# A change to a kernel

A Trainium2 kernel in Tile for eight cores. Each change is traced through the code before it is run; then its result is given, and at the end why.

## The inputs

From the reference program:

~~~python
D_MODEL = 1024
BATCH = 1
SEQ = 256
DEPTH = 2
GROUP_WIDTH = D_MODEL // 4
N_GROUPS = 5
MIX_WIDTH = N_GROUPS * GROUP_WIDTH
POOL_WINDOWS = (2, 4, 8, 16)
POOL_CH = GROUP_WIDTH // len(POOL_WINDOWS)
CONV_WIDTH = 31
SHORT_CONV_WIDTH = 3
DIFF_HEADS = 4
DIFF_HEAD_DIM = GROUP_WIDTH // (2 * DIFF_HEADS)
MEM_HEADS = 4
MEM_HEAD_DIM = GROUP_WIDTH // MEM_HEADS
N_MEM = 256
Q_BLOCK = 128
PEER_HEADS = 8
PEER_N_KEYS = 128
PEER_N_EXPERTS = PEER_N_KEYS * PEER_N_KEYS
PEER_TOPK = 16
PEER_QUERY_DIM = 256
PEER_HALF = PEER_QUERY_DIM // 2
PEER_CHUNK = 128
EPS = 1e-6
IN_COLS = 10 * GROUP_WIDTH
IN_SPLITS = (GROUP_WIDTH, 3 * GROUP_WIDTH, 6 * GROUP_WIDTH, 9 * GROUP_WIDTH)
kernel_name = 'hybrid_parallel_groups_peer_encoder'
_drawn_inputs = setup_float32
def setup_float32(seed: int = 0) -> dict:
    key = jax.random.key(0)
    ks = jax.random.split(key, 24)
    f32 = jnp.float32
    nrm = lambda k, shape, sc: jax.random.normal(k, shape, f32) * sc
    gain = lambda k, shape: 1.0 + 0.02 * jax.random.normal(k, shape, f32)
    L = DEPTH
    return {
        'x': nrm(ks[0], (BATCH, SEQ, D_MODEL), 1.0),
        'mem': nrm(ks[1], (BATCH, N_MEM, D_MODEL), 1.0),
        'norm_mix': gain(ks[2], (L, D_MODEL)),
        'w_in': nrm(ks[3], (L, D_MODEL, IN_COLS), D_MODEL ** -0.5),
        'pool_w': nrm(ks[4], (L, len(POOL_WINDOWS), POOL_CH, POOL_CH), POOL_CH ** -0.5),
        'pool_scale': 1.0 + 0.1 * jax.random.normal(ks[5], (L, GROUP_WIDTH), f32),
        'conv_dw': nrm(ks[6], (L, CONV_WIDTH, GROUP_WIDTH), CONV_WIDTH ** -0.5),
        'conv_ln_g': gain(ks[7], (L, GROUP_WIDTH)),
        'conv_ln_b': nrm(ks[8], (L, GROUP_WIDTH), 0.02),
        'conv_pw': nrm(ks[9], (L, GROUP_WIDTH, GROUP_WIDTH), GROUP_WIDTH ** -0.5),
        'diff_qk_norm': gain(ks[10], (L, 2, DIFF_HEAD_DIM)),
        'diff_lambda': nrm(ks[11], (L, 4, DIFF_HEAD_DIM), 0.1),
        'diff_subln': gain(ks[12], (L, 2 * DIFF_HEAD_DIM)),
        'sconv_w': nrm(ks[13], (L, SHORT_CONV_WIDTH, GROUP_WIDTH), SHORT_CONV_WIDTH ** -0.5),
        'mem_norm': gain(ks[14], (L, D_MODEL)),
        'w_mem_kv': nrm(ks[15], (L, D_MODEL, 2 * GROUP_WIDTH), D_MODEL ** -0.5),
        'mem_qk_norm': gain(ks[16], (L, 2, MEM_HEAD_DIM)),
        'group_norm': gain(ks[17], (L, MIX_WIDTH)),
        'w_out': nrm(ks[18], (L, MIX_WIDTH, D_MODEL), MIX_WIDTH ** -0.5),
        'norm_ffn': gain(ks[19], (L, D_MODEL)),
        'peer_wq': nrm(ks[20], (L, D_MODEL, PEER_HEADS * PEER_QUERY_DIM), D_MODEL ** -0.5),
        'peer_subkeys': nrm(ks[21], (L, PEER_HEADS, 2, PEER_N_KEYS, PEER_HALF), PEER_HALF ** -0.5),
        'peer_u': nrm(ks[22], (L, PEER_N_EXPERTS, D_MODEL), D_MODEL ** -0.5),
        'peer_v': nrm(ks[23], (L, PEER_N_EXPERTS, D_MODEL), 0.1),
    }
def setup_float32(seed=0):
    import zlib
    import numpy as np
    out = dict(_drawn_inputs(seed))
    spreads = {}
    factors = {'conv_ln_g': 4.754,
     'conv_ln_b': 5.908,
     'diff_qk_norm': 3.719,
     'diff_subln': 6.019,
     'mem_norm': 4.048,
     'mem_qk_norm': 4.144,
     'group_norm': 2.714,
     'norm_ffn': 7.435}
    for name, (base, spread) in spreads.items():
        noise = np.random.default_rng([zlib.crc32(name.encode()), seed]).standard_normal(out[name].shape)
        drawn = base * np.exp(spread * noise) if base else spread * noise
        out[name] = __import__('jax').numpy.asarray(drawn.astype(out[name].dtype))
    for name, factor in factors.items():
        out[name] = (out[name] * factor).astype(out[name].dtype)
    return out
def setup_inputs():
    return {k: jnp.asarray(v).astype(jnp.bfloat16) for k, v in setup_float32(0).items()}
~~~

## The kernel

This version passes the check below. Parts that the changes do not touch are left out, as marked.

~~~python
import math
import numpy as np
import ml_dtypes
import concourse.bass as bass
from concourse import mybir
ALU = mybir.AluOpType
AF = mybir.ActivationFunctionType
AX = mybir.AxisListType
f32 = mybir.dt.float32
bf = mybir.dt.bfloat16
i32 = mybir.dt.int32
u32 = mybir.dt.uint32
u16 = mybir.dt.uint16
G8 = [list(range(8))]
EPS = 1e-6
T = 16
def input_shard_spec():
    A = ("core_a", "core_b", "hbm")
    return {
        "peer_u": (None, A, None),
        "peer_v": (None, A, None),
        "peer_wq": (None, None, A),
# ... lines 23 to 28 left out
    }
def core_table():
    t = np.zeros((8, 128, 8), np.float32)
    for c in range(8):
# ... lines 33 to 41 left out
    return t
def pool_table():
    t = np.arange(256)
    out = np.zeros((4, 128, 2, 256), np.float32)
    for g, w in enumerate((2, 4, 8, 16)):
        lo = np.clip(t - w // 2, 0, 256)
        hi = np.clip(t + w // 2, 0, 256)
        m = ((t[:, None] >= lo[None]) & (t[:, None] < hi[None])) / (hi - lo)[None]
        m = m - np.eye(256)
        out[g] = m.reshape(2, 128, 256).transpose(1, 0, 2)
    return out.astype(ml_dtypes.bfloat16)
def block_ones(n, half):
    t = np.zeros((n, 2), np.float32)
    t[:half, 0] = 1
    t[half:, 1] = 1
    return t
DUMP = None
def kernel(tc, ins, outs):
    nc = tc.nc
    V, S, Pl, PE = nc.vector, nc.scalar, nc.gpsimd, nc.tensor
# ... lines 62 to 68 left out
    ):
        def dump(name, ap):
            if DUMP is not None:
                DUMP(nc, name, ap)
# ... lines 73 to 75 left out
        def pm(shape, dt=f32, name="mm"):
            return PM.tile(shape, dt, name=name, tag="mm")
        def pa(shape, dt=f32, name="acc"):
            return PA.tile(shape, dt, name=name, tag="acc")
        ld = nc.sync.dma_start
        identf = C.tile([128, 128], f32, name="identf")
        V.memset(identf[:], 1.0)
        Pl.affine_select(out=identf[:], in_=identf[:], pattern=[[-1, 128]], compare_op=ALU.is_equal,
                         fill=0.0, base=0, channel_multiplier=1)
        ident = C.tile([128, 128], bf, name="ident")
        V.tensor_copy(out=ident[:], in_=identf[:])
        onesf = C.tile([128, 128], f32, name="onesf")
        V.memset(onesf[:], 1.0)
        iot = C.tile([128, 128, T], bf, name="iot")
        Pl.iota(iot[:], [[1, 128], [0, T]], base=0, channel_multiplier=0, allow_small_or_imprecise_dtypes=True)
        xt = W.tile([128, 2, 1024], bf, name="xt", tag="big1")
        ld(out=xt[:], in_=ins["x"][0].rearrange("(c p) d -> p c d", p=128))
        cst = C.tile([128, 8], f32, name="cst")
        ld(out=cst[:], in_=nc.inline_tensor(core_table(), name="core_table")[bass.ds(pid, 1)].rearrange("c p k -> p (c k)"))
        band = C.tile([128, 2, 256], bf, name="band")
        blk64 = C.tile([128, 2], f32, name="blk64")
        V.tensor_copy(out=blk64[:, 0:1], in_=cst[:, 7:8])
        V.tensor_scalar(out=blk64[:, 1:2], in0=cst[:, 7:8], scalar1=-1.0, scalar2=1.0, op0=ALU.mult, op1=ALU.add)
        blk32 = C.tile([64, 2], f32, name="blk32")
# ... lines 100 to 102 left out
        def load_mix(l):
            w = {}
            w_in = ins["w_in"][l].rearrange("(k p) n -> p k n", p=128)
            wA = C.tile([128, 8, 160], bf, name=f"wA{l}", tag="w_wA")
            wB = C.tile([128, 8, 320], bf, name=f"wB{l}", tag="w_wB")
# ... lines 108 to 117 left out
            prm = C.tile([40, 128], bf, name=f"prm{l}", tag="w_prm")
# ... lines 119 to 141 left out
            pc = C.tile([128, 40], f32, name=f"pc{l}")
            V.tensor_copy(out=pc[:], in_=pp[:])
            w["pc"] = pc
            G = C.tile([128, 4], f32, name=f"G{l}")
# ... lines 146 to 148 left out
            cw = C.tile([34, 32], bf, name=f"cw{l}", tag="w_cw")
# ... lines 150 to 153 left out
            taps = C.tile([32, 34], f32, name=f"taps{l}")
            V.tensor_copy(out=taps[:], in_=cp[:])
            diag = C.tile([32, 31, 32], bf, name=f"diag{l}", tag="w_diag")
# ... lines 157 to 159 left out
            pw = C.tile([64, 32], bf, name=f"plw{l}", tag="w_plw")
            ld(out=pw[:], in_=ins["pool_w"][l, bass.ds(hd, 1), :, bass.ds(sd * 32, 32)].rearrange("g c d -> (g c) d"))
            w["plw"] = pw
            cpw = C.tile([128, 2, 256], bf, name=f"cpw{l}", tag="w_cpw")
            lg(out=cpw[:], in_=ins["conv_pw"][l].rearrange("(j p) d -> p j d", p=128))
            w["cpw"] = cpw
            lp = C.tile([128, 4, 32], bf, name=f"lp{l}", tag="w_lp")
            lg(out=lp[:], in_=ins["diff_lambda"][l:l + 1].partition_broadcast(128).rearrange("p o a b -> p (o a) b"))
            lm = C.tile([128, 2, 32], f32, name=f"lm{l}", tag="w_lm")
            V.tensor_tensor(out=lm[:], in0=lp[:, 0::2, :], in1=lp[:, 1::2, :], op=ALU.mult)
            ls = C.tile([128, 4], f32, name=f"ls{l}")
# ... lines 171 to 173 left out
            lam = C.tile([128, 1], f32, name=f"lam{l}")
            V.scalar_tensor_tensor(out=lam[:], in0=ls[:, 2:3], scalar=li, in1=ls[:, 3:4], op0=ALU.add, op1=ALU.subtract)
            w["lam"], w["li"] = lam, li
            sl = C.tile([128, 1], f32, name=f"sl{l}")
# ... lines 178 to 180 left out
            sg = C.tile([128, 2], f32, name=f"sg{l}")
# ... lines 182 to 185 left out
            woA = C.tile([128, 4, 2, 128], bf, name=f"woA{l}", tag="w_woA")
            woP = C.tile([64, 8, 2, 128], bf, name=f"woP{l}", tag="w_woP")
            woC = C.tile([128, 2, 128], bf, name=f"woC{l}", tag="w_woC")
# ... lines 189 to 197 left out
        def load_mem(l, w):
            wk = C.tile([128, 8, 128], bf, name=f"wkv{l}", tag="w_wkv")
            src = ins["w_mem_kv"][l].rearrange("(k p) n -> p k n", p=128)
            ld(out=wk[:, :, 0:64], in_=src[:, :, bass.ds(hd * 64, 64)])
            ld(out=wk[:, :, 64:128], in_=src[:, :, bass.ds(hd * 64 + 256, 64)])
            wh = C.tile([128, 2, 8, 128], bf, name=f"wkh{l}", tag="w_wkh")
            for k in range(8):
                g = w["pc"][:, 32 + k:33 + k]
                V.tensor_scalar(out=wh[:, 0, k], in0=wk[:, k], scalar1=g, scalar2=None, op0=ALU.mult)
                V.scalar_tensor_tensor(out=wh[:, 1, k], in0=wk[:, k], scalar=g, in1=wh[:, 0, k], op0=ALU.mult, op1=ALU.subtract)
            w["wkv"] = wh
        def load_route(l, w):
            wq = C.tile([128, 8, 256], bf, name=f"wq{l}")
            lg = nc.gpsimd.dma_start if l == 0 else ld
            lg(out=wq[:], in_=ins["peer_wq"][l].rearrange("(k p) n -> p k n", p=128))
            sk = C.tile([128, 2, 128], bf, name=f"sk{l}")
            lg(out=sk[:], in_=ins["peer_subkeys"][l, 0].rearrange("j k c -> k j c"))
            sp = pm([128, 2, 128], bf)
            for j in range(2):
                PE.transpose(sp[:, j], sk[:, j], ident[:])
            skT = C.tile([128, 2, 128], f32, name=f"skT{l}")
            S.copy(out=skT[:], in_=sp[:])
            w["wq"], w["skT"] = wq, skT
        uT = C.tile([128, 8, 2048], bf, name="uT")
        def load_u(l):
            for q in range(4):
                nc.sync.dma_start_transpose(out=uT[:, :, q * 512:(q + 1) * 512], in_=ins["peer_u"][l, q * 512:(q + 1) * 512, :])
        vt = C.tile([128, 16, 1024], bf, name="vt")
        def load_v(l, q0, q1, gate):
            v = ins["peer_v"][l].rearrange("(e p) d -> p e d", p=128)
            for q in range(q0, q1):
                V.tensor_copy(out=vt[0:1, 2 * q, 0:1], in_=gate)
                ld(out=vt[:, 2 * q:2 * q + 2], in_=v[:, 2 * q:2 * q + 2])
        def rsqrt(dst, src, shape, tag, iters=2):
            y = D.tile(shape, f32, name=tag + "y", tag=tag + "y")
            t = D.tile(shape, f32, name=tag + "t", tag=tag + "t")
            V.tensor_scalar(out=y[:].bitcast(i32), in0=src.bitcast(i32), scalar1=-0.5, scalar2=1597463007.0,
                            op0=ALU.mult, op1=ALU.add)
            for i in range(iters):
                V.scalar_tensor_tensor(out=t[:], in0=y[:], scalar=-0.5, in1=y[:], op0=ALU.mult, op1=ALU.mult)
                V.tensor_tensor(out=t[:], in0=t[:], in1=src, op=ALU.mult)
                V.scalar_tensor_tensor(out=(dst if i == iters - 1 else y[:]), in0=t[:], scalar=1.5, in1=y[:],
                                       op0=ALU.add, op1=ALU.mult)
        def rcol_of(ss, tag):
            r = D.tile([128, 2], f32, name=tag + "r", tag=tag + "r")
            rsqrt(r[:], ss, [128, 2], tag + "q")
            return r
        def rrow_of(r, tag, dt):
            dg = D.tile([128, 2, 128], f32, name="dg", tag="dg")
            ps = pm([128, 2, 128])
            for c in range(2):
                V.tensor_scalar(out=dg[:, c], in0=identf[:], scalar1=r[:, c:c + 1], scalar2=None, op0=ALU.mult)
                PE.matmul(ps[:, c], lhsT=onesf[:], rhs=dg[:, c], start=True, stop=True)
            row = D.tile([128, 256], dt, name=tag + "row", tag=tag + "row")
            S.copy(out=row[:], in_=ps[:].rearrange("p c t -> p (c t)"))
            return row
        w0 = load_mix(0)
        ld(out=band[:], in_=nc.inline_tensor(pool_table(), name="pool_table")[bass.ds(hd, 1)].rearrange("g p c t -> p (g c) t"))
        mt = W.tile([128, 2, 1024], bf, name="mt", tag="big2")
        nc.scalar.dma_start(out=mt[:], in_=ins["mem"][0].rearrange("(c p) d -> p c d", p=128))
        xs0 = W.tile([128, 2, 128], bf, name="xs0")
# ... lines 259 to 261 left out
        ss0 = C.tile([128, 4], f32, name="ss0")
        junk = W.tile([128, 1024], bf, name="junk", tag="oa")
        for c in range(2):
            S.activation(out=junk[:], in_=xt[:, c], func=AF.Square, scale=1.0 / 32, accum_out=ss0[:, c:c + 1])
        V.tensor_scalar(out=ss0[:, 0:2], in0=ss0[:, 0:2], scalar1=EPS, scalar2=None, op0=ALU.add)
        xall = D.tile([128, 8, 516], bf, name="xall", tag="xall")
# ... lines 268 to 278 left out
        xres = C.tile([128, 2, 128], f32, name="xres")
        V.tensor_copy(out=xres[:], in_=xs0[:])
        for c in range(2):
            S.activation(out=junk[:], in_=mt[:, c], func=AF.Square, scale=1.0 / 32, accum_out=ss0[:, 2 + c:3 + c])
        V.tensor_scalar(out=ss0[:, 2:4], in0=ss0[:, 2:4], scalar1=EPS, scalar2=None, op0=ALU.add)
        memT = C.tile([128, 8, 256], bf, name="memT")
# ... lines 285 to 291 left out
        rm = C.tile([128, 2], f32, name="rmem")
        V.tensor_copy(out=rm[:], in_=rmem[:])
        bias = C.tile([128, 256], f32, name="bias")
        Pl.iota(bias[:], [[-1, 256]], base=0, channel_multiplier=1, allow_small_or_imprecise_dtypes=True)
        V.tensor_scalar(out=bias[:], in0=bias[:], scalar1=cst[:, 0:1], scalar2=None, op0=ALU.add)
        S.activation(out=bias[:], in_=bias[:], func=AF.Abs)
        V.tensor_scalar(out=bias[:], in0=bias[:], scalar1=cst[:, 1:2], scalar2=None, op0=ALU.mult)
        kT = C.tile([128, 256], f32, name="kT")
        hpad = C.tile([32, 286], bf, name="hpad")
        V.memset(hpad[:], 0.0)
        spad = C.tile([32, 258], f32, name="spad")
        V.memset(spad[:], 0.0)
        def mem_kv(l, w):
            ps = pm([128, 2, 128])
            for c in range(2):
                for q in range(2):
                    for k in range(8):
                        PE.matmul(ps[:, c], lhsT=memT[:, k, c * 128:(c + 1) * 128], rhs=w["wkv"][:, q, k], start=(k + q == 0), stop=(k + q == 8))
            kv = C.tile([128, 2, 128], bf, name=f"kvm{l}", tag="w_kvm")
            kf = D.tile([128, 2, 64], f32, name="kvf", tag="kvf")
            for c in range(2):
                S.activation(out=kv[:, c, 64:128], in_=ps[:, c, 64:128], func=AF.Copy, scale=rm[:, c:c + 1])
                S.activation(out=kf[:, c], in_=ps[:, c, 0:64], func=AF.Copy, scale=rm[:, c:c + 1])
            sq = D.tile([128, 2, 64], f32, name="kvsq", tag="kvsq")
            V.tensor_tensor(out=sq[:], in0=kf[:], in1=kf[:], op=ALU.mult)
            st = D.tile([128, 2], f32, name="kvst", tag="kvst")
            V.tensor_reduce(out=st[:], in_=sq[:], axis=AX.X, op=ALU.add)
            V.tensor_scalar(out=st[:], in0=st[:], scalar1=1.0 / 64, scalar2=EPS, op0=ALU.mult, op1=ALU.add)
            rs = D.tile([128, 2], f32, name="kvrs", tag="kvrs")
            rsqrt(rs[:], st[:], [128, 2], "kvq")
            kn = C.tile([128, 2, 128], f32, name=f"kn{l}")
            V.memset(kn[:], 0.0)
            for c in range(2):
                V.tensor_scalar(out=kn[:, c, 64:128], in0=kf[:, c], scalar1=rs[:, c:c + 1], scalar2=None, op0=ALU.mult)
            w["kvm"] = kv
            tkm = pm([128, 2, 128])
            for c in range(2):
                PE.transpose(tkm[:, c], kn[:, c], identf[:])
            kmt = C.tile([128, 256], f32, name=f"kmt{l}", tag="w_kmt")
            S.copy(out=kmt[64:128], in_=tkm[64:128].rearrange("p c t -> p (c t)"))
            w["kmt"] = kmt
        mem_kv(0, w0)
        def mixer(l, w, xall, ssv, W):
# ... lines 335 to 350 left out
            rq = W.tile([128, 2], f32, name="rq")
            V.tensor_tensor(out=rq[:], in0=r[:], in1=cst[:, 2:4], op=ALU.mult)
            qk = W.tile([128, 256], f32, name="qk")
            qo = W.tile([128, 128], f32, name="qo")
            kvp = W.tile([128, 2, 128], bf, name="kvp")
            for c in range(2):
                S.activation(out=qk[:, 128 + 64 * c:192 + 64 * c], in_=psB[c][:, 128:192], func=AF.Copy, scale=r[:, c:c + 1])
            V.tensor_scalar(out=qo[:], in0=psB[0][:, 0:128], scalar1=rq[:, 0:1], scalar2=None, op0=ALU.mult)
            V.scalar_tensor_tensor(out=qk[:, 0:128], in0=psB[1][:, 0:128], scalar=rq[:, 1:2], in1=qo[:], op0=ALU.mult, op1=ALU.add)
            sq = W.tile([128, 8, 32], f32, name="sqk")
            V.tensor_tensor(out=sq[:].rearrange("p a b -> p (a b)"), in0=qk[:], in1=qk[:], op=ALU.mult)
            s8 = W.tile([128, 8], f32, name="s8")
            V.tensor_reduce(out=s8[:], in_=sq[:], axis=AX.X, op=ALU.add)
            mq = W.tile([128, 1], f32, name="mq")
            V.tensor_tensor(out=mq[:], in0=s8[:, 2:3], in1=s8[:, 3:4], op=ALU.add)
            V.tensor_scalar(out=s8[:, 2:4], in0=mq[:].broadcast_to([128, 2]), scalar1=0.5, scalar2=None, op0=ALU.mult)
            V.tensor_scalar(out=s8[:], in0=s8[:], scalar1=1.0 / 32, scalar2=EPS, op0=ALU.mult, op1=ALU.add)
            r8 = W.tile([128, 8], f32, name="r8")
            rsqrt(r8[:], s8[:], [128, 8], "r8")
            qkn = W.tile([128, 256], f32, name="qkn")
            V.tensor_tensor(out=qkn[:].rearrange("p (a b) -> p a b", b=32), in0=qk[:].rearrange("p (a b) -> p a b", b=32),
                            in1=r8[:].unsqueeze(2).broadcast_to([128, 8, 32]), op=ALU.mult)
            for c in range(2):
                S.activation(out=kvp[:, c], in_=psB[c][:, 192:320], func=AF.Copy, scale=r[:, c:c + 1])
            pA = W.tile([128, 256], f32, name="pA")
            V.tensor_tensor(out=pA[:], in0=psA[:], in1=rrow[:], op=ALU.mult)
            th = W.tile([32, 256], f32, name="th")
            S.activation(out=th[:], in_=pA[32:64], func=AF.Tanh, scale=0.5)
            t2 = W.tile([32, 256], f32, name="t2")
            V.scalar_tensor_tensor(out=t2[:], in0=th[:], scalar=1.0, in1=pA[0:32], op0=ALU.add, op1=ALU.mult)
            V.tensor_scalar(out=hpad[:, 15:271], in0=t2[:], scalar1=0.5, scalar2=None, op0=ALU.mult)
            cps = pm([128, 2, 32])
            for c in range(2):
                for k in range(31):
                    PE.matmul(cps[:, c], lhsT=hpad[:, c * 128 + k:c * 128 + k + 128], rhs=w["diag"][:, k], start=(k == 0), stop=(k == 30))
            cg = W.tile([32, 256], f32, name="cg")
            S.copy(out=cg[:], in_=pA[96:128])
            hh = W.tile([32, 256], f32, name="hh")
            S.copy(out=hh[:], in_=pA[64:96])
            bg = W.tile([32, 256], f32, name="bg")
            V.tensor_tensor(out=bg[:], in0=psG[:], in1=rrow[0:32], op=ALU.mult)
            pp = pm([64, 256])
            for c in range(2):
                PE.matmul(pp[:], lhsT=kvp[:, c, 64:128], rhs=band[:, c], start=(c == 0), stop=(c == 1))
            pl = W.tile([64, 256], bf, name="pl")
            S.copy(out=pl[:], in_=pp[:])
            py = pm([32, 256])
            PE.matmul(py[:], lhsT=w["plw"][:], rhs=pl[:], start=True, stop=True)
            csn = D.tile([128, 72], bf, name="csn", tag="csn")
            S.copy(out=csn[:, 0:64], in_=cps[:].rearrange("p c k -> p (c k)"))
            psn = D.tile([64, 256], bf, name="psn", tag="psn")
            psq = W.tile([64, 256], f32, name="psq")
            S.activation(out=psn[0:32], in_=py[:], func=AF.Copy, scale=w["sg"][0:32, 1:2])
            S.activation(out=psq[0:32], in_=py[:], func=AF.Square, scale=w["pc"][0:32, 21:22])
            Pl.tensor_tensor(out=spad[:, 1:257], in0=hh[:], in1=cg[:], op=ALU.mult)
            sa = W.tile([32, 256], f32, name="sa")
            tp = w["taps"]
            V.tensor_scalar(out=sa[:], in0=spad[:, 0:256], scalar1=tp[:, 31:32], scalar2=None, op0=ALU.mult)
            for i in (1, 2):
                V.scalar_tensor_tensor(out=sa[:], in0=spad[:, i:i + 256], scalar=tp[:, 31 + i:32 + i], in1=sa[:], op0=ALU.mult, op1=ALU.add)
            V.tensor_tensor(out=psq[32:64], in0=sa[:], in1=bg[:], op=ALU.mult)
            S.activation(out=psn[32:64], in_=psq[32:64], func=AF.Copy, scale=w["pc"][32:64, 1:2])
            Pl.tensor_tensor(out=psq[32:64], in0=psq[32:64], in1=psq[32:64], op=ALU.mult)
            tq = pa([128, 128])
            PE.transpose(tq[:], qkn[:, 0:128], identf[:])
            tk = pa([64, 2, 128])
            for c in range(2):
                PE.transpose(tk[:, c], qkn[:, 128 + 64 * c:192 + 64 * c], identf[:])
            S.copy(out=kT[64:128], in_=w["kmt"][64:128])
            S.copy(out=kT[0:64], in_=tk[:].rearrange("p c t -> p (c t)"))
            qz = W.tile([128, 3, 128], f32, name="qz")
            for j in (2, 0, 1):
                V.tensor_scalar(out=qz[:, j], in0=tq[:], scalar1=w["G"][:, j:j + 1], scalar2=None, op0=ALU.mult)
            scm = pa([128, 256])
            PE.matmul(scm[:], lhsT=qz[:, 2], rhs=kT[:], start=True, stop=True)
            sc = pa([128, 2, 256])
            for j in range(2):
                PE.matmul(sc[:, j], lhsT=qz[:, j], rhs=kT[:], start=True, stop=True)
            nm = W.tile([128, 3], f32, name="nm")
            z = W.tile([128, 3], f32, name="z")
            pr = W.tile([128, 3, 256], bf, name="pr")
            rz = W.tile([128, 4], f32, name="rz")
            sb = W.tile([128, 2, 256], f32, name="sb")
            V.tensor_reduce(out=nm[:, 2:3], in_=scm[:], axis=AX.X, op=ALU.max, negate=True)
            S.activation(out=pr[:, 2], in_=scm[:], func=AF.Exp, bias=nm[:, 2:3], accum_out=z[:, 2:3])
            for j in range(2):
                V.tensor_tensor(out=sb[:, j], in0=sc[:, j], in1=bias[:], op=ALU.add)
                V.tensor_reduce(out=nm[:, j:j + 1], in_=sb[:, j], axis=AX.X, op=ALU.max, negate=True)
                S.activation(out=pr[:, j], in_=sb[:, j], func=AF.Exp, bias=nm[:, j:j + 1], accum_out=z[:, j:j + 1])
            pst = pm([128, 2, 2])
            for c in range(2):
                PE.matmul(pst[:, c], lhsT=psq[:, c * 128:(c + 1) * 128], rhs=blk32[:], start=True, stop=True)
            V.tensor_copy(out=csn[:, 64:72].bitcast(f32), in_=pst[:].rearrange("p c g -> p (c g)"))
            crv = D.tile([128, 8, 72], bf, name="crv", tag="crv")
            prv = D.tile([64, 8, 256], bf, name="prv", tag="grv")
            with tc.collective(replica_groups=G8, shared_outs=[crv[:], prv[:]], sems=1) as cc:
                n = cc.remote_dma_broadcast_einops(crv[:].bitcast(u16), csn[:].bitcast(u16), remote_sem=cc.sems[0], repeat="R p f -> S p R f")
                n += cc.remote_dma_broadcast_einops(prv[:], psn[:], remote_sem=cc.sems[0], repeat="R p f -> S p R f")
                cc.wait_inc(cc.sems[0], n, acquire=[crv[:], prv[:]])
            load_v(l, 0, 2, crv[0:1, 0, 0:1])
            V.reciprocal(out=rz[:, 0:3], in_=z[:])
            V.tensor_tensor(out=rz[:, 3:4], in0=rz[:, 1:2], in1=w["lam"][:], op=ALU.mult)
            p1 = W.tile([128, 256], f32, name="p1")
            V.tensor_scalar(out=p1[:], in0=pr[:, 1], scalar1=rz[:, 3:4], scalar2=None, op0=ALU.mult)
            aa = W.tile([128, 256], bf, name="aa")
            V.scalar_tensor_tensor(out=aa[:], in0=pr[:, 0], scalar=rz[:, 0:1], in1=p1[:], op0=ALU.mult, op1=ALU.subtract)
            at = pa([128, 4, 128], bf)
            for c in range(2):
                PE.transpose(at[:, 2 + c], pr[:, 2, c * 128:(c + 1) * 128], ident[:])
            for c in range(2):
                PE.transpose(at[:, c], aa[:, c * 128:(c + 1) * 128], ident[:])
            aT = W.tile([128, 4, 128], bf, name="aT")
            S.copy(out=aT[:, 2:4], in_=at[:, 2:4])
            V.tensor_copy(out=aT[:, 0:2], in_=at[:, 0:2])
            ov = pa([128, 128])
            for c in range(2):
                PE.matmul(ov[:, 0:64], lhsT=aT[:, c], rhs=kvp[:, c, 0:64], start=(c == 0), stop=(c == 1))
            ovm = pa([128, 64])
            for c in range(2):
                PE.matmul(ovm[:], lhsT=aT[:, 2 + c], rhs=w["kvm"][:, c, 64:128], start=(c == 0), stop=(c == 1))
            osq = W.tile([128, 64], f32, name="osq")
            od = W.tile([128, 2], f32, name="od")
            S.activation(out=osq[:], in_=ov[:, 0:64], func=AF.Square, accum_out=od[:, 0:1])
            on = W.tile([128, 128], f32, name="on")
            S.activation(out=on[:, 64:128], in_=ovm[:], func=AF.Copy, scale=rz[:, 2:3])
            V.tensor_scalar(out=od[:, 0:1], in0=od[:, 0:1], scalar1=1.0 / 64, scalar2=EPS, op0=ALU.mult, op1=ALU.add)
            rsqrt(od[:, 1:2], od[:, 0:1], [128, 1], "od")
            V.tensor_scalar(out=on[:, 0:64], in0=ov[:, 0:64], scalar1=od[:, 1:2], scalar2=None, op0=ALU.mult)
            ot = pa([128, 128])
            PE.transpose(ot[:], on[:], identf[:])
            asn = D.tile([128, 132], bf, name="asn", tag="asn")
            asq = W.tile([128, 128], f32, name="asq")
            S.activation(out=asq[:], in_=ot[:], func=AF.Square, scale=w["sl"][:])
            V.tensor_scalar(out=asn[:, 0:128], in0=ot[:], scalar1=w["sg"][:, 0:1], scalar2=None, op0=ALU.mult)
            ast = pa([128, 2])
            PE.matmul(ast[:], lhsT=asq[:], rhs=blk64[:], start=True, stop=True)
            V.tensor_scalar(out=asn[:, 128:132].bitcast(f32), in0=ast[:], scalar1=1.0 / 256, scalar2=EPS / 4, op0=ALU.mult, op1=ALU.add)
            hc = W.tile([128, 2, 8, 32], f32, name="hc")
            mv = W.tile([128, 2, 2], f32, name="mv")
            bs = W.tile([128, 2, 6], f32, name="bs")
            for c in range(2):
                V.tensor_copy(out=hc[:, c], in_=crv[:, :, c * 32:(c + 1) * 32])
                V.bn_stats(out=bs[:, c], in_=hc[:, c].rearrange("p r k -> p (r k)"))
                V.bn_aggr(out=mv[:, c], in_=bs[:, c])
            ve = W.tile([128, 2], f32, name="ve")
            V.tensor_scalar(out=ve[:], in0=mv[:, :, 1], scalar1=EPS, scalar2=None, op0=ALU.add)
            rv = W.tile([128, 2], f32, name="rv")
            rsqrt(rv[:], ve[:], [128, 2], "lnq")
            hn = W.tile([128, 2, 256], bf, name="hn")
            for c in range(2):
                V.tensor_scalar(out=hn[:, c], in0=hc[:, c].rearrange("p r k -> p (r k)"), scalar1=mv[:, c, 0:1], scalar2=rv[:, c:c + 1], op0=ALU.subtract, op1=ALU.mult)
            hT = pm([128, 2, 2, 128], bf)
            for j in range(2):
                for c in range(2):
                    PE.transpose(hT[:, j, c], hn[:, c, j * 128:(j + 1) * 128], ident[:])
            si = W.tile([128, 2, 256], bf, name="si")
            zz = W.tile([128, 2, 256], f32, name="zz")
            tz = W.tile([128, 2, 256], f32, name="tz")
            for j in range(2):
                S.activation(out=zz[:, j], in_=hT[:, j].rearrange("p c t -> p (c t)"), func=AF.Identity, scale=w["pc"][:, 14 + j:15 + j],
                             bias=w["pc"][:, 16 + j:17 + j])
                S.activation(out=tz[:, j], in_=zz[:, j], func=AF.Tanh, scale=0.5)
            V.tensor_scalar(out=tz[:], in0=tz[:], scalar1=0.5, scalar2=0.5, op0=ALU.mult, op1=ALU.add)
            V.tensor_tensor(out=si[:], in0=tz[:], in1=zz[:], op=ALU.mult)
            gs = W.tile([128, 2, 3], f32, name="gs")
            yct = pm([128, 2, 256])
            for c in range(2):
                for j in range(2):
                    PE.matmul(yct[:, c], lhsT=si[:, j, c * 128:(c + 1) * 128], rhs=w["cpw"][:, j], start=(j == 0), stop=(j == 1))
            yj = W.tile([128, 256], f32, name="yj")
            for c in range(2):
                S.activation(out=yj[:], in_=yct[:, c], func=AF.Square, accum_out=gs[:, c, 2:3])
            ycs = pm([128, 2, 256])
            for m in range(2):
                for j in range(2):
                    PE.matmul(ycs[:, m], lhsT=w["cpw"][:, j, m * 128:(m + 1) * 128], rhs=si[:, j], start=(j == 0), stop=(j == 1))
            yc = W.tile([128, 2, 256], bf, name="yc")
            for m in range(2):
                S.activation(out=yc[:, m], in_=ycs[:, m], func=AF.Copy, scale=w["pc"][:, 12 + m:13 + m])
            V.tensor_reduce(out=gs[:, :, 0:2], in_=crv[:, :, 64:72].bitcast(f32).rearrange("p r (c g) -> p c g r", c=2), axis=AX.X, op=ALU.add)
            gm = W.tile([128, 6], f32, name="gm")
            V.tensor_scalar(out=gm[:], in0=gs[:].rearrange("p c g -> p (c g)"), scalar1=1.0 / 256, scalar2=EPS, op0=ALU.mult, op1=ALU.add)
            gr = W.tile([128, 2, 3], f32, name="gr")
            rsqrt(gr[:].rearrange("p c g -> p (c g)"), gm[:], [128, 6], "gr")
            for c in range(2):
                pg = pm([128, 3, 128])
                for R in range(8):
                    PE.matmul(pg[:, 0:2].rearrange("p g d -> p (g d)"), lhsT=prv[:, R, c * 128:(c + 1) * 128],
                              rhs=w["woP"][:, R].rearrange("p g d -> p (g d)"), start=(R == 0), stop=(R == 7))
                for j in range(2):
                    PE.matmul(pg[:, 2], lhsT=yc[:, j, c * 128:(c + 1) * 128], rhs=w["woC"][:, j], start=(j == 0), stop=(j == 1))
                for g in range(3):
                    V.scalar_tensor_tensor(out=xres[:, c], in0=pg[:, g], scalar=gr[:, c, g:g + 1], in1=xres[:, c], op0=ALU.mult, op1=ALU.add)
            arv = D.tile([128, 8, 132], bf, name="arv", tag="arv")
            with tc.collective(replica_groups=G8, shared_outs=[arv[:]], sems=1) as cc:
                n = cc.remote_dma_broadcast_einops(arv[:].bitcast(u16), asn[:].bitcast(u16), remote_sem=cc.sems[0], repeat="R p f -> S p R f")
                cc.wait_inc(cc.sems[0], n, acquire=[arv[:]])
            ga = W.tile([128, 2, 2], f32, name="ga")
            V.tensor_reduce(out=ga[:], in_=arv[:, :, 128:132].bitcast(f32).rearrange("p (h s) g -> p s g h", s=2), axis=AX.X, op=ALU.add)
            gb = W.tile([128, 2, 2], f32, name="gb")
            rsqrt(gb[:].rearrange("p c g -> p (c g)"), ga[:].rearrange("p c g -> p (c g)"), [128, 4], "ga")
            for c in range(2):
                pt = pa([128, 2, 128])
                for h in range(4):
                    PE.matmul(pt[:].rearrange("p g d -> p (g d)"), lhsT=arv[:, 2 * h + c, 0:128],
                              rhs=w["woA"][:, h].rearrange("p g d -> p (g d)"), start=(h == 0), stop=(h == 3))
                for g in range(2):
                    V.scalar_tensor_tensor(out=xres[:, c], in0=pt[:, g], scalar=gb[:, c, g:g + 1], in1=xres[:, c], op0=ALU.mult, op1=ALU.add)
            load_v(l, 2, 4, arv[0:1, 0, 0:1])
        def gather_x(gcol):
            xs = D.tile([128, 516], bf, name="xsn", tag="xsn")
            ps = pm([128, 2, 128])
            for c in range(2):
                PE.transpose(ps[:, c], xres[:, c], identf[:])
            pf = ps[:].rearrange("p c t -> p (c t)")
            S.activation(out=xs[:, 0:256], in_=pf, func=AF.Copy, scale=gcol)
            V.scalar_tensor_tensor(out=xs[:, 256:512], in0=pf, scalar=gcol, in1=xs[:, 0:256], op0=ALU.mult, op1=ALU.subtract)
            sj = D.tile([128, 128], f32, name="sj", tag="sj")
            s2 = D.tile([128, 2], f32, name="s2", tag="s2")
            for c in range(2):
                S.activation(out=sj[:], in_=xres[:, c], func=AF.Square, accum_out=s2[:, c:c + 1])
            V.tensor_scalar(out=xs[:, 512:516].bitcast(f32), in0=s2[:], scalar1=1.0 / 1024, scalar2=EPS / 8, op0=ALU.mult, op1=ALU.add)
            xa = D.tile([128, 8, 516], bf, name="xall", tag="xall")
            with tc.collective(replica_groups=G8, shared_outs=[xa[:]], sems=1) as cc:
                n = cc.remote_dma_broadcast_einops(xa[:].bitcast(u16), xs[:].bitcast(u16), remote_sem=cc.sems[0], repeat="R p f -> S p R f")
                cc.wait_inc(cc.sems[0], n, acquire=[xa[:]])
            ssv = D.tile([128, 2], f32, name="ssv", tag="ssv")
            V.tensor_reduce(out=ssv[:], in_=xa[:, :, 512:516].bitcast(f32).rearrange("p r c -> p c r"), axis=AX.X, op=ALU.add)
            return xa, ssv
        def ffn(l, w, xa, ssv, W):
            load_v(l, 4, 8, xa[0:1, 0, 0:1])
            r = rcol_of(ssv, "ff")
            qT = W.tile([128, 2, 256], f32, name="qT")
            for j in range(2):
                ps = pm([128, 256])
                for q in range(2):
                    for k in range(8):
                        PE.matmul(ps[:], lhsT=w["wq"][:, k, j * 128:(j + 1) * 128], rhs=xa[:, k, 256 * q:256 * q + 256], start=(k + q == 0), stop=(k + q == 8))
                (V.tensor_copy if j else S.copy)(out=qT[:, j], in_=ps[:])
                if j == 0:
                    rrow = rrow_of(r, "ff", bf)
            xn = W.tile([128, 8, 256], bf, name="xn")
            V.tensor_tensor(out=xn[:], in0=xa[:, :, 0:256], in1=rrow[:].unsqueeze(1).broadcast_to([128, 8, 256]), op=ALU.mult)
            scs = []
            for c in range(2):
                sc = pm([128, 2, 128])
                for j in range(2):
                    PE.matmul(sc[:, j], lhsT=qT[:, j, c * 128:(c + 1) * 128], rhs=w["skT"][:, j], start=True, stop=True)
                scs.append(sc)
            act = W.tile([128, 16, 256], bf, name="act")
            def umm(e2):
                ps = pa([128, 2, 256])
                for i in range(2):
                    e = 2 * e2 + i
                    for k in range(8):
                        PE.matmul(ps[:, i], lhsT=uT[:, k, e * 128:(e + 1) * 128], rhs=xn[:, k], start=(k == 0), stop=(k == 7))
                S.activation(out=act[:, 2 * e2:2 * e2 + 2], in_=ps[:], func=AF.Gelu)
            def topk(c):
                sc = scs[c]
                v1 = D.tile([128, 2, 16], f32, name="v1", tag=f"v1{c}")
                x1 = D.tile([128, 2, 16], u32, name="x1", tag=f"x1{c}")
                for j in range(2):
                    mr = D.tile([128, 128], f32, name="mr", tag=f"mr{j}")
# ... lines 614 to 618 left out
                cand = D.tile([128, 16, 16], f32, name="cand", tag="cand")
                V.tensor_tensor(out=cand[:], in0=v1[:, 0].unsqueeze(2).broadcast_to([128, 16, 16]),
                                in1=v1[:, 1].unsqueeze(1).broadcast_to([128, 16, 16]), op=ALU.add)
                best = D.tile([128, 16], f32, name="best", tag=f"best{c}")
                ci = D.tile([128, 16], u32, name="ci", tag=f"ci{c}")
                cv = cand[:].rearrange("p a b -> p (a b)")
                m2 = D.tile([128, 256], f32, name="m2", tag="m2")
# ... lines 626 to 630 left out
                rt = D.tile([128, 3, 16], bf, name="rt", tag=f"rt{c}")
                ex = D.tile([128, 16], f32, name="ex", tag=f"ex{c}")
                zz = D.tile([128, 2], f32, name="zg", tag=f"zg{c}")
                V.tensor_scalar(out=ex[:], in0=best[:], scalar1=best[:, 0:1], scalar2=r[:, c:c + 1], op0=ALU.subtract, op1=ALU.mult)
                S.activation(out=ex[:], in_=ex[:], func=AF.Exp, accum_out=zz[:, 0:1])
                ab = D.tile([128, 2, 16], u32, name="ab", tag=f"ab{c}")
                V.tensor_single_scalar(out=ab[:, 0], in_=ci[:], scalar=4, op=ALU.logical_shift_right)
                V.tensor_single_scalar(out=ab[:, 1], in_=ci[:], scalar=15, op=ALU.bitwise_and)
                abf = D.tile([128, 2, 16], bf, name="abf", tag=f"abf{c}")
                V.tensor_copy(out=abf[:], in_=ab[:])
                x1f = D.tile([128, 2, 16], bf, name="x1f", tag=f"x1f{c}")
                V.tensor_copy(out=x1f[:], in_=x1[:])
                E1 = D.tile([128, 2, 16, 16], bf, name="E1", tag="E1")
# ... lines 644 to 650 left out
                rrv = D.tile([16, 3, 8, 16], bf, name="rrv", tag=f"rrv{c}")
                with tc.collective(replica_groups=G8, shared_outs=[rrv[:]], sems=1) as cc:
                    n = cc.remote_dma_broadcast_einops(rrv[:], rt[:], remote_sem=cc.sems[0], rearrange="R (S p) f k -> S p f R k")
                    cc.wait_inc(cc.sems[0], n, acquire=[rrv[:]])
                return rrv
            H = W.tile([128, 16, 2, 128], bf, name="H")
            def slots(c, rrv):
                tr = pm([128, 3, T], bf)
                for i in range(3):
                    PE.transpose(tr[:, i], rrv[:, i].rearrange("p r k -> p (r k)"), ident[0:16, 0:16])
                sl = D.tile([128, 3, T], bf, name="slots", tag=f"slots{c}")
                S.copy(out=sl[:], in_=tr[:])
                oa = W.tile([128, 128, T], bf, name="oa", tag=f"oa{c}")
                ob = W.tile([128, 128, T], bf, name="ob", tag=f"ob{c}")
                V.tensor_tensor(out=oa[:], in0=iot[:], in1=sl[:, 0].unsqueeze(1).broadcast_to([128, 128, T]), op=ALU.is_equal)
                V.tensor_tensor(out=oa[:], in0=oa[:], in1=sl[:, 2].unsqueeze(1).broadcast_to([128, 128, T]), op=ALU.mult)
                V.tensor_tensor(out=ob[:], in0=iot[:], in1=sl[:, 1].unsqueeze(1).broadcast_to([128, 128, T]), op=ALU.is_equal)
                return oa, ob
            def gmat(c, o):
                oa, ob = o
                gsn = D.tile([128, 8, 16, T], bf, name="gsn", tag="gsn")
                for q in range(4):
                    ps = pm([128, 4, 128])
                    for t in range(4):
                        PE.matmul(ps[:, t], lhsT=ob[:, :, 4 * q + t], rhs=oa[:, :, 4 * q + t], start=True, stop=True)
                    (V.tensor_copy if q % 2 else S.copy)(
                        out=gsn[:, :, :, 4 * q:4 * q + 4].rearrange("p s i t -> p t (s i)"), in_=ps[:])
                grv = D.tile([128, 8, 16, T], bf, name="grv", tag="grv")
                with tc.collective(replica_groups=G8, shared_outs=[grv[:]], sems=1) as cc:
                    n = cc.remote_dma_broadcast_einops(grv[:].rearrange("p r i t -> p r (i t)"), gsn[:].rearrange("p s i t -> p s (i t)"), remote_sem=cc.sems[0], rearrange="R p S f -> S p R f")
                    cc.wait_inc(cc.sems[0], n, acquire=[grv[:]])
                V.tensor_tensor(out=H[:, :, c].rearrange("p i (r t) -> p i r t", t=T), in0=act[:, :, c * 128:(c + 1) * 128].rearrange("p i (r t) -> p i r t", t=T),
                                in1=grv[:].rearrange("p r i t -> p i r t"), op=ALU.mult)
            for e2 in range(5):
                umm(e2)
# ... lines 686 to 695 left out
            vsn = D.tile([128, 8, 2, 128], bf, name="vsn", tag="gsn")
            for c in range(2):
                for q in range(2):
                    ps = pa([128, 512])
                    for e in range(16):
                        PE.matmul(ps[:], lhsT=H[:, e, c], rhs=vt[:, e, q * 512:(q + 1) * 512], start=(e == 0), stop=(e == 15))
                    (V.tensor_copy if q else S.copy)(out=vsn[:, 4 * q:4 * q + 4, c, :], in_=ps[:].rearrange("p (s d) -> p s d", d=128))
            frv = D.tile([128, 8, 256], bf, name="frv", tag="frv")
            with tc.collective(replica_groups=G8, shared_outs=[frv[:]], sems=1) as cc:
                n = cc.remote_dma_broadcast_einops(frv[:], vsn[:].rearrange("p s c d -> p s (c d)"), remote_sem=cc.sems[0], rearrange="R p S f -> S p R f")
                cc.wait_inc(cc.sems[0], n, acquire=[frv[:]])
            ps = pm([128, 256])
            for R in range(8):
                PE.matmul(ps[:], lhsT=ident[:], rhs=frv[:, R], start=(R == 0), stop=(R == 7))
            V.tensor_tensor(out=xres[:], in0=ps[:].rearrange("p (c d) -> p c d", c=2), in1=xres[:], op=ALU.add)
        load_u(0)
        def mixer_(*a):
            with tc.sbuf_pool(name="mixw", bufs=1) as P_:
                mixer(*a, P_)
        def ffn_(*a):
            with tc.sbuf_pool(name="ffnw", bufs=1) as P_:
                ffn(*a, P_)
        mixer_(0, w0, xall, ss0[:, 0:2])
        xa, ssv = gather_x(w0["pc"][:, 30:31])
        w1 = load_mix(1)
        load_mem(1, w1)
        load_route(1, w1)
        mem_kv(1, w1)
        ffn_(0, w0, xa, ssv)
        xa, ssv = gather_x(w0["pc"][:, 31:32])
        mixer_(1, w1, xa, ssv[:])
        xa, ssv = gather_x(w1["pc"][:, 30:31])
        ffn_(1, w1, xa, ssv)
        xo = D.tile([128, 256], bf, name="xo", tag="xo")
        V.tensor_copy(out=xo[:], in_=xres[:].rearrange("p c d -> p (c d)"))
        xf = D.tile([128, 8, 256], bf, name="xf", tag="frv")
        with tc.collective(replica_groups=G8, shared_outs=[xf[:]], sems=1) as cc:
            n = cc.remote_dma_broadcast_einops(xf[:], xo[:], remote_sem=cc.sems[0], repeat="R p f -> S p R f")
            cc.wait_inc(cc.sems[0], n, acquire=[xf[:]])
        for c in range(2):
            ld(out=out[0, c * 128:(c + 1) * 128, :].rearrange("p (r d) -> p r d", r=8), in_=xf[:, :, c * 128:(c + 1) * 128])
~~~

## The check

Each version is built for the chip and then run in the instruction-level simulator with its race detector on. The run must end, and the outputs must be finite and agree with the reference within bounds. A version can fail by a data race, a semaphore race, a deadlock, NaN or inf, wrong values, a read of memory that it has not written, or a refusal by the build. The simulator fills memory that was never written with NaN and refuses most reads of bytes that still belong to an earlier tile. Tile gives a tile its slot at its first write; tiles of one tag take their slots in the order in which the code first writes them, while other ready work may be reordered; a deadlock over slots is found when the kernel is built.

## Change 1, to the kernel above

~~~diff
--- before.py
+++ after.py
@@ -411,6 +411,16 @@
             V.tensor_tensor(out=psq[32:64], in0=sa[:], in1=bg[:], op=ALU.mult)
             S.activation(out=psn[32:64], in_=psq[32:64], func=AF.Copy, scale=w["pc"][32:64, 1:2])
             Pl.tensor_tensor(out=psq[32:64], in0=psq[32:64], in1=psq[32:64], op=ALU.mult)
+            pst = pm([128, 2, 2])
+            for c in range(2):
+                PE.matmul(pst[:, c], lhsT=psq[:, c * 128:(c + 1) * 128], rhs=blk32[:], start=True, stop=True)
+            V.tensor_copy(out=csn[:, 64:72].bitcast(f32), in_=pst[:].rearrange("p c g -> p (c g)"))
+            crv = D.tile([128, 8, 72], bf, name="crv", tag="crv")
+            prv = D.tile([64, 8, 256], bf, name="prv", tag="grv")
+            with tc.collective(replica_groups=G8, shared_outs=[crv[:], prv[:]], sems=1) as cc:
+                n = cc.remote_dma_broadcast_einops(crv[:].bitcast(u16), csn[:].bitcast(u16), remote_sem=cc.sems[0], repeat="R p f -> S p R f")
+                n += cc.remote_dma_broadcast_einops(prv[:], psn[:], remote_sem=cc.sems[0], repeat="R p f -> S p R f")
+                cc.wait_inc(cc.sems[0], n, acquire=[crv[:], prv[:]])
             tq = pa([128, 128])
             PE.transpose(tq[:], qkn[:, 0:128], identf[:])
             tk = pa([64, 2, 128])
@@ -437,16 +447,6 @@
                 V.tensor_tensor(out=sb[:, j], in0=sc[:, j], in1=bias[:], op=ALU.add)
                 V.tensor_reduce(out=nm[:, j:j + 1], in_=sb[:, j], axis=AX.X, op=ALU.max, negate=True)
                 S.activation(out=pr[:, j], in_=sb[:, j], func=AF.Exp, bias=nm[:, j:j + 1], accum_out=z[:, j:j + 1])
-            pst = pm([128, 2, 2])
-            for c in range(2):
-                PE.matmul(pst[:, c], lhsT=psq[:, c * 128:(c + 1) * 128], rhs=blk32[:], start=True, stop=True)
-            V.tensor_copy(out=csn[:, 64:72].bitcast(f32), in_=pst[:].rearrange("p c g -> p (c g)"))
-            crv = D.tile([128, 8, 72], bf, name="crv", tag="crv")
-            prv = D.tile([64, 8, 256], bf, name="prv", tag="grv")
-            with tc.collective(replica_groups=G8, shared_outs=[crv[:], prv[:]], sems=1) as cc:
-                n = cc.remote_dma_broadcast_einops(crv[:].bitcast(u16), csn[:].bitcast(u16), remote_sem=cc.sems[0], repeat="R p f -> S p R f")
-                n += cc.remote_dma_broadcast_einops(prv[:], psn[:], remote_sem=cc.sems[0], repeat="R p f -> S p R f")
-                cc.wait_inc(cc.sems[0], n, acquire=[crv[:], prv[:]])
             load_v(l, 0, 2, crv[0:1, 0, 0:1])
             V.reciprocal(out=rz[:, 0:3], in_=z[:])
             V.tensor_tensor(out=rz[:, 3:4], in0=rz[:, 1:2], in1=w["lam"][:], op=ALU.mult)
@@ -454,6 +454,21 @@
             V.tensor_scalar(out=p1[:], in0=pr[:, 1], scalar1=rz[:, 3:4], scalar2=None, op0=ALU.mult)
             aa = W.tile([128, 256], bf, name="aa")
             V.scalar_tensor_tensor(out=aa[:], in0=pr[:, 0], scalar=rz[:, 0:1], in1=p1[:], op0=ALU.mult, op1=ALU.subtract)
+            mv = W.tile([128, 2, 2], f32, name="mv")
+            bs = W.tile([128, 2, 6], f32, name="bs")
+            hc = W.tile([128, 2, 8, 32], bf, name="hc")
+            Pl.tensor_copy(out=hc[:], in_=crv[:, :, 0:64].rearrange("p r (c k) -> p c r k", c=2))
+            for c in range(2):
+                V.bn_stats(out=bs[:, c], in_=hc[:, c].rearrange("p r k -> p (r k)"))
+            for c in range(2):
+                V.bn_aggr(out=mv[:, c], in_=bs[:, c])
+            ve = W.tile([128, 2], f32, name="ve")
+            V.tensor_scalar(out=ve[:], in0=mv[:, :, 1], scalar1=EPS, scalar2=None, op0=ALU.add)
+            rv = W.tile([128, 2], f32, name="rv")
+            rsqrt(rv[:], ve[:], [128, 2], "lnq")
+            hn = W.tile([128, 2, 256], bf, name="hn")
+            for c in range(2):
+                V.tensor_scalar(out=hn[:, c], in0=hc[:, c].rearrange("p r k -> p (r k)"), scalar1=mv[:, c, 0:1], scalar2=rv[:, c:c + 1], op0=ALU.subtract, op1=ALU.mult)
             at = pa([128, 4, 128], bf)
             for c in range(2):
                 PE.transpose(at[:, 2 + c], pr[:, 2, c * 128:(c + 1) * 128], ident[:])
@@ -476,29 +491,6 @@
             V.tensor_scalar(out=od[:, 0:1], in0=od[:, 0:1], scalar1=1.0 / 64, scalar2=EPS, op0=ALU.mult, op1=ALU.add)
             rsqrt(od[:, 1:2], od[:, 0:1], [128, 1], "od")
             V.tensor_scalar(out=on[:, 0:64], in0=ov[:, 0:64], scalar1=od[:, 1:2], scalar2=None, op0=ALU.mult)
-            ot = pa([128, 128])
-            PE.transpose(ot[:], on[:], identf[:])
-            asn = D.tile([128, 132], bf, name="asn", tag="asn")
-            asq = W.tile([128, 128], f32, name="asq")
-            S.activation(out=asq[:], in_=ot[:], func=AF.Square, scale=w["sl"][:])
-            V.tensor_scalar(out=asn[:, 0:128], in0=ot[:], scalar1=w["sg"][:, 0:1], scalar2=None, op0=ALU.mult)
-            ast = pa([128, 2])
-            PE.matmul(ast[:], lhsT=asq[:], rhs=blk64[:], start=True, stop=True)
-            V.tensor_scalar(out=asn[:, 128:132].bitcast(f32), in0=ast[:], scalar1=1.0 / 256, scalar2=EPS / 4, op0=ALU.mult, op1=ALU.add)
-            hc = W.tile([128, 2, 8, 32], f32, name="hc")
-            mv = W.tile([128, 2, 2], f32, name="mv")
-            bs = W.tile([128, 2, 6], f32, name="bs")
-            for c in range(2):
-                V.tensor_copy(out=hc[:, c], in_=crv[:, :, c * 32:(c + 1) * 32])
-                V.bn_stats(out=bs[:, c], in_=hc[:, c].rearrange("p r k -> p (r k)"))
-                V.bn_aggr(out=mv[:, c], in_=bs[:, c])
-            ve = W.tile([128, 2], f32, name="ve")
-            V.tensor_scalar(out=ve[:], in0=mv[:, :, 1], scalar1=EPS, scalar2=None, op0=ALU.add)
-            rv = W.tile([128, 2], f32, name="rv")
-            rsqrt(rv[:], ve[:], [128, 2], "lnq")
-            hn = W.tile([128, 2, 256], bf, name="hn")
-            for c in range(2):
-                V.tensor_scalar(out=hn[:, c], in0=hc[:, c].rearrange("p r k -> p (r k)"), scalar1=mv[:, c, 0:1], scalar2=rv[:, c:c + 1], op0=ALU.subtract, op1=ALU.mult)
             hT = pm([128, 2, 2, 128], bf)
             for j in range(2):
                 for c in range(2):
@@ -512,6 +504,19 @@
                 S.activation(out=tz[:, j], in_=zz[:, j], func=AF.Tanh, scale=0.5)
             V.tensor_scalar(out=tz[:], in0=tz[:], scalar1=0.5, scalar2=0.5, op0=ALU.mult, op1=ALU.add)
             V.tensor_tensor(out=si[:], in0=tz[:], in1=zz[:], op=ALU.mult)
+            ot = pa([128, 128])
+            PE.transpose(ot[:], on[:], identf[:])
+            asn = D.tile([128, 132], bf, name="asn", tag="asn")
+            asq = W.tile([128, 128], f32, name="asq")
+            S.activation(out=asq[:], in_=ot[:], func=AF.Square, scale=w["sl"][:])
+            V.tensor_scalar(out=asn[:, 0:128], in0=ot[:], scalar1=w["sg"][:, 0:1], scalar2=None, op0=ALU.mult)
+            ast = pa([128, 2])
+            PE.matmul(ast[:], lhsT=asq[:], rhs=blk64[:], start=True, stop=True)
+            V.tensor_scalar(out=asn[:, 128:132].bitcast(f32), in0=ast[:], scalar1=1.0 / 256, scalar2=EPS / 4, op0=ALU.mult, op1=ALU.add)
+            arv = D.tile([128, 8, 132], bf, name="arv", tag="arv")
+            with tc.collective(replica_groups=G8, shared_outs=[arv[:]], sems=1) as cc:
+                n = cc.remote_dma_broadcast_einops(arv[:].bitcast(u16), asn[:].bitcast(u16), remote_sem=cc.sems[0], repeat="R p f -> S p R f")
+                cc.wait_inc(cc.sems[0], n, acquire=[arv[:]])
             gs = W.tile([128, 2, 3], f32, name="gs")
             yct = pm([128, 2, 256])
             for c in range(2):
@@ -541,10 +546,6 @@
                     PE.matmul(pg[:, 2], lhsT=yc[:, j, c * 128:(c + 1) * 128], rhs=w["woC"][:, j], start=(j == 0), stop=(j == 1))
                 for g in range(3):
                     V.scalar_tensor_tensor(out=xres[:, c], in0=pg[:, g], scalar=gr[:, c, g:g + 1], in1=xres[:, c], op0=ALU.mult, op1=ALU.add)
-            arv = D.tile([128, 8, 132], bf, name="arv", tag="arv")
-            with tc.collective(replica_groups=G8, shared_outs=[arv[:]], sems=1) as cc:
-                n = cc.remote_dma_broadcast_einops(arv[:].bitcast(u16), asn[:].bitcast(u16), remote_sem=cc.sems[0], repeat="R p f -> S p R f")
-                cc.wait_inc(cc.sems[0], n, acquire=[arv[:]])
             ga = W.tile([128, 2, 2], f32, name="ga")
             V.tensor_reduce(out=ga[:], in_=arv[:, :, 128:132].bitcast(f32).rearrange("p (h s) g -> p s g h", s=2), axis=AX.X, op=ALU.add)
             gb = W.tile([128, 2, 2], f32, name="gb")
@@ -557,7 +558,7 @@
                 for g in range(2):
                     V.scalar_tensor_tensor(out=xres[:, c], in0=pt[:, g], scalar=gb[:, c, g:g + 1], in1=xres[:, c], op0=ALU.mult, op1=ALU.add)
             load_v(l, 2, 4, arv[0:1, 0, 0:1])
-        def gather_x(gcol):
+        def gather_x(gcol, pre=None):
             xs = D.tile([128, 516], bf, name="xsn", tag="xsn")
             ps = pm([128, 2, 128])
             for c in range(2):
@@ -570,6 +571,8 @@
             for c in range(2):
                 S.activation(out=sj[:], in_=xres[:, c], func=AF.Square, accum_out=s2[:, c:c + 1])
             V.tensor_scalar(out=xs[:, 512:516].bitcast(f32), in0=s2[:], scalar1=1.0 / 1024, scalar2=EPS / 8, op0=ALU.mult, op1=ALU.add)
+            if pre is not None:
+                S.activation(out=sj[0:1, 0:1], in_=s2[0:1, 0:1], func=pre, scale=0.0)
             xa = D.tile([128, 8, 516], bf, name="xall", tag="xall")
             with tc.collective(replica_groups=G8, shared_outs=[xa[:]], sems=1) as cc:
                 n = cc.remote_dma_broadcast_einops(xa[:].bitcast(u16), xs[:].bitcast(u16), remote_sem=cc.sems[0], repeat="R p f -> S p R f")
@@ -722,7 +725,7 @@
         load_route(1, w1)
         mem_kv(1, w1)
         ffn_(0, w0, xa, ssv)
-        xa, ssv = gather_x(w0["pc"][:, 31:32])
+        xa, ssv = gather_x(w0["pc"][:, 31:32], AF.Exp)
         mixer_(1, w1, xa, ssv[:])
         xa, ssv = gather_x(w1["pc"][:, 30:31])
         ffn_(1, w1, xa, ssv)
~~~

### Trace

1. The diff in order.
 - Hunk 1/2: `pst`, the `csn[:, 64:72]` copy and the `crv`/`prv` collective move from after the softmax loop to before `tq`. They touch tags "mm", "crv", "grv" and one semaphore.
 - Hunk 3: `mv`, `bs`, `hc`, `ve`, `rv`, `hn` move before `at`. `hc` becomes bf16, filled by one `Pl.tensor_copy`, and the two stats loops are split.
 - Hunk 4/5: `ot`, `asn`, `asq`, `ast` move after `si`. They touch tags "acc", "asn" and "asq".
 - Hunk 5/6: the `arv` collective moves from after the `pg` loop to directly after `asn`.
 - Hunk 7/8/9: `gather_x` gains `pre`, which adds one 1-element Exp writing `sj`. One call passes `AF.Exp`.

2. Is every byte sent by the first collective written before it? `csn[:, 0:64]` comes from `cps`, 2 x 32 = 64 columns. `csn[:, 64:72].bitcast(f32)` is 4 floats, from `pst` 2 x 2. `psn[0:32]` comes from `py` and `psn[32:64]` from `psq[32:64]`. All four writes are printed above the collective. `psq[0:32]` is the Square of `py`; `psq[32:64]` is squared in place on `Pl` after `psn[32:64]` reads it. Tile orders that WAR and the later matmul read. No byte is missing.

3. Does the early `pst` alter PSUM slot order into a cycle? "mm" order in the printed part was `cps, pp, py, pst, hT, yct, ycs, pg, pg`, and it still is. The releases of `cps` (copy to `csn`), `pp` (to `pl`) and `py` (the two activations) stand before `pst` and do not need it. "acc" order was `tq, tk, scm, sc, at, ov, ovm, ot, ast, pt, pt`; it is unchanged. `ot` waits at most on earlier tiles, whose readers (`qz`, `kT`, `nm`, `pr`, `sb`, `aT`, `osq`, `on` among them) are all written above it. The pool depths are left out, but no new ordering of first writes exists.

4. Can the moved waits stop the cores against each other? Each core sends `csn` and `psn`, which need nothing from the attention part. `hn` now precedes `V.tensor_copy(out=aT[:, 0:2]...)`, so attention may wait for `crv`; yet no core's `crv` send needs `aT`. The `arv` send needs `asn`, thus `on`, thus `aT`; none needs `arv`. Collective order on every core remains `crv/prv`, `arv`, `xa`. No cycle.

5. Receive buffers in layer 1: `prv` uses tag "grv", last held by the second `grv` of `ffn`, read by the `H` multiply. Order of first writes is prv, grv, grv, prv, as before. `arv` of layer 1 follows `load_v(l, 2, 4, arv[0:1, 0, 0:1])` of layer 0. `crv` and `prv` are still read after `arv` arrives, in the `gs` reduce and the `pg` matmuls; `arv` carries its own tag, so they are not overwritten. The acquire in each `cc.wait_inc` precedes the first read.

6. Is the new GpSimd copy legal and right? Both operands are SBUF; the Trainium skill's GPSIMD page denies that engine only PSUM. The source `crv[:, :, 0:64]` split as (c k) gives [128, 2, 8, 32], which is `hc`. For c=0, r=0 it takes columns 0..31; for c=1, r=7 columns 32..63 of row 7, the same as the old `crv[:, :, c * 32:(c + 1) * 32]`. The preceding `Pl` work is on `psq` and shares no bytes with it; the data arrives through the collective wait, and `V.bn_stats` waits by Tile's tracked dependency.

7. Does bf16 `hc` lose precision? `crv` is already bf16, so the copy is exact. The VectorE page gives fp32 internal compute; `bs` and `mv` remain f32. Each `bn_stats` reads 256 elements, as before, and `bn_aggr` c reads `bs[:, c]`, written in the loop before. `hn` takes f32 [P,1] scalars of one dtype from `mv` and `rv`. The values stay the same.

8. Names and scratch: `rsqrt` with "lnq" now runs before `ot` but after no change to "od"; the tags differ. `asn` is complete before its send: columns 0:128 from `ot`, 128:132 as two floats from `ast`. `hc` halves from 2048 to 1024 bytes per partition, so space shrinks.

9. The `pre` Exp reads `s2[0:1, 0:1]`, written by accum_out for c=0, and computes exp(0) = 1 for finite input. It writes `sj`, which nothing reads afterwards. Exp without a bias argument also occurs in `topk`. The default `None` skips it in two calls.

10. Crossbar transposes from `load_u` beside remote writes: Tile serializes transposes against remote-DMA sends, and moving the sends leaves that tracking in place. The second load's position is left out.

11. Weighing: no fault was found. The riskiest new access is `Pl.tensor_copy` reading `crv`, closed by `cc.wait_inc(cc.sems[0], n, acquire=[crv[:], prv[:]])`. The remaining risk is a builder rule about the bf16 statistics or the earlier collectives; a pass is forecast.

Verdict before the run: it passes the check (chance of passing: 86 in 100).

### Result

The version passed the check.

## Why change 1 passed

A near version produced NaN or inf:

~~~text
concourse.bass_interp.WorkerFailure: Worker process crashed during simulation: 1 (exit code 1), 2 (exit code 1), 4 (exit code 1), 5 (exit code 1), 6 (exit code 1), 7 (exit code 1), 8 (exit code 1)
Worker 1 raised bass_rust.NonfiniteError: dt.float32@s2_1505_set:[[2, 1], [1, 1]]_acted has 1 nonfinite elements, 100%
(The other workers' errors are in this exception's `raised`, and on stderr.)
~~~

From that version to this one:

~~~diff
--- before.py
+++ after.py
@@ -573,5 +573,5 @@
             V.tensor_scalar(out=xs[:, 512:516].bitcast(f32), in0=s2[:], scalar1=1.0 / 1024, scalar2=EPS / 8, op0=ALU.mult, op1=ALU.add)
             if pre is not None:
-                S.activation(out=sj[0:1, 0:1], in_=s2[0:1, 0:1], func=pre)
+                S.activation(out=sj[0:1, 0:1], in_=s2[0:1, 0:1], func=pre, scale=0.0)
             xa = D.tile([128, 8, 516], bf, name="xall", tag="xall")
             with tc.collective(replica_groups=G8, shared_outs=[xa[:]], sems=1) as cc:
~~~

The place most easily broken is the added one-element Exp in `gather_x`. Its input `s2[0:1, 0:1]` is the sum of the squares of 128 elements of `xres`, written by `accum_out=s2[:, c:c + 1]` for c=0. Unit-variance `x` alone gives about 128, before the mixer and FFN additions. Exp exceeds fp32's range above about 88.7.

The passing line is `S.activation(out=sj[0:1, 0:1], in_=s2[0:1, 0:1], func=pre, scale=0.0)`. The deciding rule is the ScalarE page's `out = func(scale * in + bias)`: any finite `s2` becomes 0, and exp(0) is 1.

The near version differs only by lacking `scale=0.0`. Its message names one float32 element of `s2`, `_acted`, as nonfinite; this is the Exp of the raw sum, in the one call that passes `AF.Exp`. The value of `s2` is not printed, but an infinite or NaN sum times 0.0 would be NaN and would fail too; since adding `scale=0.0` alone made the run pass, `s2` was finite and its Exp was not. Nothing printed reads `sj` after this write, so the near version's fault was the nonfinite value on the way, which the check forbids.

The moved collectives keep their order and their sources. `acquire=[crv[:], prv[:]]` makes this core's later reads of `crv`, the `Pl.tensor_copy` included, wait for the count. The bf16 `hc` copies bf16 `crv` exactly.

The trace in hindsight. The forecast was right. Step 9 decided it: with the zero scale it computes "exp(0) = 1 for finite input", and its count of two calls that skip the Exp is right out of three. It did not say that the raw sum would overflow, and step 11 ranked the `Pl.tensor_copy` as the riskiest access. Step 3 lacked the pool depths, and argued from the unchanged order of first writes instead; step 10 lacked the position of the second `load_u`. Both said so. The pass settles, in the simulator, step 11's doubt about the bf16 statistics and the earlier collectives; the order of transposes and sends on a chip was not run.

To carry over. When an added activation computes a value that nothing uses, check its result over the real range of its input, here Exp of a sum of 128 squares, because a nonfinite result of an activation fails this check even if it is never read.
